# A change to a kernel

A Trainium2 kernel in raw Bass for eight cores. Each change is traced through the code before it is run; then its result is given, and at the end why.

## The inputs

From the reference program:

~~~python
D_MODEL = 1024
BATCH = 8
SEQ = 4096
DEPTH = 2
N_EVEN = (DEPTH + 1) // 2
N_ODD = DEPTH // 2
D_A = D_MODEL // 2
CONV_WIDTH = 31
CONV_PAD = CONV_WIDTH // 2
N_POOL = 4
POOL_WINDOWS = (2, 4, 8, 16)
D_B = D_MODEL // 2
G_POOL = D_B // N_POOL
N_FOURIER = 4
D_C = D_MODEL // 2
H_C = D_C // N_FOURIER
N_SGU = 4
D_D = D_MODEL // 2
H_D = D_D // N_SGU
CHUNK = 128
D_IN_EVEN = 2 * D_A + D_B
D_IN_ODD = D_C + 2 * D_D
D_MIX = D_A + D_B
D_FF = ((8 * D_MODEL // 3 + 255) // 256) * 256
EPS = 1e-6
kernel_name = "hybrid_conv_pool_fourier_sgu_encoder"
def setup_inputs(seed: int = 0) -> dict:
    key = jax.random.key(seed)
    ks = jax.random.split(key, 24)
    f32 = jnp.float32
    nrm = lambda k, shape, scale: jax.random.normal(k, shape, f32) * scale
    return {
        'x': jax.random.normal(ks[0], (BATCH, SEQ, D_MODEL), f32),
        'mix_norm_g': 1.0 + nrm(ks[1], (DEPTH, D_MODEL), 0.02),
        'ffn_norm_g': 1.0 + nrm(ks[2], (DEPTH, D_MODEL), 0.02),
        'ev_w_in': nrm(ks[3], (N_EVEN, D_MODEL, D_IN_EVEN), D_MODEL ** -0.5),
        'ev_conv_w': nrm(ks[4], (N_EVEN, CONV_WIDTH, D_A), CONV_WIDTH ** -0.5),
        'ev_conv_b': nrm(ks[5], (N_EVEN, D_A), 0.02),
        'ev_ln_g': 1.0 + nrm(ks[6], (N_EVEN, D_A), 0.02),
        'ev_ln_b': nrm(ks[7], (N_EVEN, D_A), 0.02),
        'ev_pool_w': nrm(ks[8], (N_EVEN, N_POOL, G_POOL, G_POOL), G_POOL ** -0.5),
        'ev_pool_scale': 1.0 + nrm(ks[9], (N_EVEN, N_POOL, G_POOL), 0.02),
        'ev_w_out': nrm(ks[10], (N_EVEN, D_MIX, D_MODEL), D_MIX ** -0.5),
        'od_w_in': nrm(ks[11], (N_ODD, D_MODEL, D_IN_ODD), D_MODEL ** -0.5),
        'od_fourier_w': nrm(ks[12], (N_ODD, N_FOURIER, H_C, H_C), H_C ** -0.5),
        'od_v_ln_g': 1.0 + nrm(ks[13], (N_ODD, N_SGU, H_D), 0.02),
        'od_v_ln_b': nrm(ks[14], (N_ODD, N_SGU, H_D), 0.02),
        'od_spatial_w': nrm(ks[15], (N_ODD, N_SGU, CHUNK, CHUNK), CHUNK ** -0.5),
        'od_spatial_b': 1.0 + nrm(ks[16], (N_ODD, N_SGU, CHUNK), 0.02),
        'od_w_out': nrm(ks[17], (N_ODD, D_MIX, D_MODEL), D_MIX ** -0.5),
        'ffn_w_gate': nrm(ks[18], (DEPTH, D_MODEL, D_FF), D_MODEL ** -0.5),
        'ffn_w_up': nrm(ks[19], (DEPTH, D_MODEL, D_FF), D_MODEL ** -0.5),
        'ffn_w_down': nrm(ks[20], (DEPTH, D_FF, D_MODEL), D_FF ** -0.5),
        'final_norm_g': 1.0 + nrm(ks[21], (D_MODEL,), 0.02),
    }
~~~

## The kernel

This version passes the check below. Parts that the changes do not touch are left out, as marked.

~~~python
import numpy as np
from contextlib import ExitStack
import concourse.bass as bass
import concourse.mybir as mybir
from concourse.bass_utils import run_bass_kernel_spmd
F32 = mybir.dt.float32
BF16 = mybir.dt.bfloat16
AF = mybir.ActivationFunctionType
ALU = mybir.AluOpType
S = 4096
D = 1024
DFF = 2816
# ... lines 13 to 15 left out
HJ = NJ // 2
# ... lines 17 to 19 left out
PH = 8
NB = S // PH
NG = 32
WINS = (2, 4, 8, 16)
PW = 261
ORDER = (3, 0, 1, 2)
# ... lines 26 to 39 left out
UP_OF = [GL.index((1, jp)) for up, jp in GL]
SUM_GU = [(3, 5, 2, ALU.add), (4, 3, 0, ALU.subtract), (5, 0, 5, ALU.subtract), (6, 1, 4, ALU.subtract)]
SUM_DN = [(3, 5, 0, ALU.subtract), (4, 2, 3, ALU.subtract), (5, 2, 5, ALU.subtract), (6, 1, 4, ALU.subtract)]
SUM_G = [(3, 5, 2, ALU.add), (4, 3, 0, ALU.subtract), (5, 0, 5, ALU.subtract), (6, 1, 4, ALU.subtract)]
SUM_H = [(3, 5, 0), (4, 2, 3), (5, 2, 5), (6, 1, 4)]
AHEAD = (1, 2)
PIECES = [[("d", up, d, kh) for d in range(nd) for up in range(2) for kh in range(2)] + [("w", j) for j in range(HJ)]
          for nd in AHEAD]
O_G, O_HT, O_SLOT, O_X = 0, 78848, 107520, 150528
O_XIN, O_HB, O_GBC, O_MISC = 183296, 195584, 199680, 207872
# ... lines 50 to 52 left out
O_XO0 = ([74752 + i * 4096 for i in range(6)] + [47424 + i * 4096 for i in range(4)] + [63808, 67904] +
         [i * 4096 for i in range(4)])
# ... lines 55 to 61 stand in the diff
for _s in range(NST):
    STREAM += [("d", up, d) for d in range(5) for up in range(2)] + [("s", 0), ("s", 1)]
    STREAM += [("w", PRD[p][1]) for p in DOWN]
AT = [(n + 2) % NSL for n in range(len(STREAM))]
AT[3:9] = [NSL, NSL + 1, 2, 0, NSL, 1]
BEFORE = [max([m for m in range(n) if AT[m] == AT[n]], default=-1) for n in range(len(STREAM))]
def item_of(st, g):
    return 19 * st + (g // 2 if g < 20 else g - 10)
def stream_places():
    at, nxt = {}, 5
    def more(place, done):
        nonlocal nxt
        at[place] = []
# ... lines 75 to 110 left out
class Event:
    def __init__(self, sem, step, value):
        self.sem, self.step, self.value, self.n = sem, step, value, 0
    def up(self, key):
# ... lines 115 to 120 stand in the diff
    def wait_ge(self, event, key):
        v = event.value[key] if self.counted else event.value.get(key, 0)
        if v > self.seen.get(id(event), 0):
            self.seen[id(event)] = v
            self.apart()
            self.held = event.sem, v
    def apart(self):
        if self.held is not None:
            self.eng.wait_ge(*self.held)
            self.held = None
    def carrying(self, operation):
        def issue(*args, **kw):
            held, self.held = self.held, None
            op = operation(*args, **kw)
            if held is not None:
                op._wait_ge(*held)
            return op
        return issue
# ... lines 139 to 143 left out
def make_consts():
# ... lines 145 to 149 left out
    edge = np.ones((4, 2, PH), dtype=np.float32)
# ... lines 151 to 165 left out
    sp = (32 * a[None, :] + b[:, None])
# ... lines 167 to 173 left out
IN_SHAPES = {
# ... lines 175 to 187 left out
    "gcs": [128, 2, 32, 128], "cs128": [128, 2, 128],
}
class Events:
    def __init__(self, es, nc, values):
        def event(name, step=1):
            return Event(es.enter_context(nc.semaphore(name)), step, values.setdefault(name, {}))
        def dma(name, n=None):
            return event(name, 16) if n is None else [event(name + str(i), 16) for i in range(n)]
        self.gain = dma("gain", 2)
# ... lines 197 to 199 left out
        self.pconsts = dma("pconsts")
        self.w_in = dma("w_in", 4)
# ... lines 202 to 207 stand in the diff
        self.y_in = self.c_in = dma("mixed_in", 4)
        self.xo = dma("xo", 10)
        self.xo_out = dma("xo_out", 16)
        self.slot = dma("slot", 5)
# ... lines 212 to 221 stand in the diff
        self.cv = event("cv")
        self.cs = event("cs")
# ... lines 224 to 233 left out
        self.sig = event("sig")
        self.pq = event("pq")
# ... lines 236 to 257 left out
        self.ln = event("ln")
# ... lines 259 to 270 left out
        self.fill = event("fill")
# ... lines 272 to 274 left out
        self.piece_p = event("piece_p")
# ... lines 276 to 279 left out
class Bufs:
    def __init__(self, nc, ps):
        base = (nc.sbuf_base + 31) // 32 * 32
        count = [0]
        def at(name, off, shape, dt):
            count[0] += 1
            return nc.alloc_sbuf_tensor_at("sb%d_%s" % (count[0], name), shape, dt, offset=base + off)
        end = [O_MISC]
        def misc(name, shape, dt):
            off = end[0]
            n = int(np.prod(shape[1:])) * (4 if dt is F32 else 2)
            end[0] += (n + 31) // 32 * 32
            return at(name, off, shape, dt)
        self.ps = ps
        self.ident = misc("ident", [128, 128], BF16)
        self.sel = misc("sel", [128, 128], BF16)
        self.pw = misc("pw", [128, 4, 128], BF16)
        self.evp = misc("evp", [128, NG, 3], F32)
        self.pscale = misc("pscale", [128, 4], F32)
        self.mask = misc("mask", [128, 16], F32)
        self.mhalf = misc("mhalf", [128, 4], F32)
        self.ss = misc("ss", [128, 8], F32)
        self.rs = misc("rs", [128, 8], F32)
        self.fss = misc("fss", [128, 8], F32)
        self.frs = misc("frs", [128, 8], F32)
# ... lines 305 to 310 stand in the diff
        self.hb3 = [at("hb", o, [128, D], BF16) for o in HB3]
        self.junk = at("junk", JUNK, [128, D], BF16)
        self.w_in0 = at("w_in0", 100544, [128, 8, 1536], BF16)
        self.hT0 = [at("hT", 125120 + i * 8192, [128, 8, 512], BF16) for i in range(2)]
        self.yTp = [at("yTp", o, [128, 4, PH, 256], BF16) for o in (0, 30720)]
        self.piece0 = [at("prep", 16384 + i * 7168, [128, 7, 512], BF16)[:] for i in range(2)]
        self.convv = at("convv", 47424, [128, NG * 5 * PH], F32)
        self.CW = [at("CW", o + i * 1280, [128, 5, 128], BF16)
                   for o, n in ((52544, 8), (141504, 6), (183296, 18)) for i in range(n)]
# ... lines 320 to 327 stand in the diff
        self.w_lo = at("w_lo", 62784, [128, 4, D], BF16)
        stt = at("stt", 66496, [128, 2 * NB], F32)
        self.stt = [[stt[:, 2 * b0 + i * n:2 * b0 + (i + 1) * n] for i in range(2)] for b0, n in zip(BLK0, BLKN)]
        t1 = at("t1", 70592, [128, 2, 2, BLKN[1]], F32)
        self.t1 = [at("t1", o, [128, 2, BLKN[1]], F32) for o in (100544, 102624, 104704)] + [t1[:, 0], t1[:, 1]]
        self.yTc = [at("yTc", o, [128, 4, PH, 256], BF16) for o in (123904, 150528)]
# ... lines 334 to 350 left out
        self.vln = at("vln", 111616, [128, 2, 512], F32)
        self.gcs = at("gcs", 115712, [128, 2, 32, 128], BF16)
# ... lines 353 to 358 left out
        self.A = [at("A", 78848 + i * 8192, [128, 32, 128], BF16) for i in range(2)]
# ... lines 360 to 374 left out
    def piece(self, l, k):
        if l == 0:
            return self.piece0[k % 2]
        return self.G[:, :, (10, 9, 8)[k % 4 % 3], :] if k < 12 else self.piece1[k % 2]
# ... lines 379 to 391 left out
def piece_buf(l, k):
    return k % 2 if l == 0 or k >= 12 else k % 4 % 3
def fourier_move(B, k, what, h, x):
    ps, b = B.ps, k % 8
# ... lines 396 to 402 left out
def sp_program(nc, counted, T, B, E):
    sp = Line(nc.sync, counted)
    dma = sp.behind(nc.sync.dma_start)
    x, xres, out = T["x"], T["xres"], T["out"]
    cdr, udr, ydr, gud, gus, wds = T["cdr"], T["udr"], T["ydr"], T["gud"], T["gus"], T["wds"]
# ... lines 408 to 431 left out
        dma(out=B.xin[k][:], in_=src).then_inc(*E.xin[k].up((n, pos)))
    def piece_store(l, k):
        it, buf, b = PIECES[l][k], B.piece(l, k), piece_buf(l, k)
        if it[0] == "w":
            dst = wds[l].rearrange("s p n -> p s n")[:, :, it[1] * 512:(it[1] + 1) * 512]
        else:
            dst = gud[l, it[1], it[2], it[3]].rearrange("p (s n) -> p s n", n=512)
        if l == 1 and k < 12:
            sp.wait_ge(E.piece_p, (l, k, 3))
        else:
            sp.wait_ge(E.piece_v, (l, k, 3))
        dma(out=dst, in_=buf).then_inc(*E.piece_out[b].up((l, k)))
    def xo_ld(l, t):
        k = XO[l][t]
# ... lines 446 to 452 stand in the diff
                sp.wait_ge(E.cv, (1, (1, 2, 5, 7)[t - 6]))
            if t == 23:
                sp.wait_ge(E.op, (0, 15))
            held = [n for n in range(t) if XO0[n] == k]
            if held:
                sp.wait_ge(E.xo_out[k], (0, held[-1]))
        else:
            src = nat(xres, t)
            if t == 0:
                sp.wait_ge(E.fp, ("a", 3, 28))
            if t >= 8:
                sp.wait_ge(E.xo_out[k], (1, t - 8))
            st = ORDER.index(t // 8)
            for i in (range(8) if st == 0 else (t % 8,)):
                sp.wait_ge(E.x_out[i], (0, st, i))
        dma(out=B.xo[l][k][:], in_=src).then_inc(*E.xo[t % 10].up((l, t)))
# ... lines 469 to 471 left out
        dma(out=perm(xres, t) if l == 0 else nat(xres, t), in_=B.xo[l][k][:]).then_inc(*E.xo_out[k].up((l, t)))
# ... lines 473 to 478 left out
    def u_load(tg):
# ... lines 480 to 482 left out
        sp.wait_ge(E.fill, "U")
# ... lines 484 to 486 left out
    dma(out=B.gain[0][:], in_=T["norm_g"][0]).then_inc(*E.gain[0].up(0))
# ... lines 488 to 490 left out
    for T_ in range(9):
        for j in range(4):
# ... lines 493 to 499 left out
            if u == 2:
                for o, i in ((B.convv, "ev_conv_v"), (B.mask, "mask"), (B.evp, "ev_vec"), (B.pscale, "ev_pscale"),
                             (B.edge, "edge")):
                    dma(out=o[:], in_=T[i]).then_inc(*E.consts.up(0))
# ... lines 504 to 522 left out
    def ln_step(hf, i):
        b0, v0, n = BLK0[hf], VO[hf], BLKN[hf]
        if 5 <= i < 18 and i % 4 == 1:
            c = (i - 5) // 4
            sp.wait_ge(E.silu_y, (hf, 8 * c + 7))
            for p in range(PH):
                dma(out=ydr.rearrange("(g h) p b -> p h g b", h=16)[p, :, 8 * c:8 * c + 8, b0:b0 + n],
# ... lines 530 to 536 left out
    for i in range(2 * NG + 2):
        if i == 8:
            piece_store(0, s)
            s += 1
# ... lines 541 to 548 stand in the diff
    dma(out=B.gain[0][:], in_=T["norm_g"][1]).then_inc(*E.gain[0].up(1))
    def slot_free(l, n):
        a, before = AT[n], BEFORE[n]
        if before < 0:
            if n == 0 and l == 0:
                sp.wait_ge(E.op, (0, 15))
            elif n == 0:
                sp.wait_ge(E.piece_out[1], (1, 17))
# ... lines 557 to 560 left out
        st, k = divmod(before, 19)
        if k < 12:
            sp.wait_ge(E.gu, (l, st, "P3", 2 * k + 1 if k < 10 else k + 10))
            if made_inline(l, before):
                sp.wait_ge(E.sum_out[a], (l, before))
        else:
            sp.wait_ge(E.dn, (l, st, DOWN[k - 12], 3))
    def load(l, n):
        a, it = AT[n], STREAM[n]
# ... lines 570 to 572 left out
        if it[0] == "d":
            v = B.weights(a)
            if it[2] < AHEAD[l]:
                if n < 4:
                    for h in range(2):
                        k = PIECES[l].index(("d", it[1], it[2], h))
                        sp.wait_ge(E.piece_out[piece_buf(l, k)], (l, k))
            else:
                m = STREAM.index(it)
                sp.wait_ge(E.sum_out[AT[m]], (l, m))
            for h in range(2):
                dma(out=v[:, h], in_=gud[l, it[1], it[2], h].rearrange("p (s n) -> p s n", n=512)
                    ).then_inc(*E.slot[a].up((l, n)))
        elif it[0] == "s":
            m = STREAM.index(it)
            sp.wait_ge(E.sum_out[AT[m]], (l, m))
            dma(out=B.single(a), in_=gus[l, it[1]]).then_inc(*E.slot[a].up((l, n)))
# ... lines 590 to 599 stand in the diff
            if t >= 3 and t + FAR[l] < NT:
                xo_ld(l, t + FAR[l])
# ... lines 602 to 610 stand in the diff
        load(l, 1)
        for n in (2, 3, 4):
            load(l, n)
    def ffn(l):
        nn = 2 * l + 1
        def sum_store(n):
            a, it = AT[n], STREAM[n]
            sp.wait_ge(E.wsum, (l, n))
            if it[0] == "s":
                dma(out=gus[l, it[1]], in_=B.single(a)).then_inc(*E.sum_out[a].up((l, n)))
            else:
                v = B.weights(a)
                for h in range(2):
                    dma(out=gud[l, it[1], it[2], h].rearrange("p (s n) -> p s n", n=512), in_=v[:, h]
# ... lines 625 to 631 left out
        def x_store(st, i):
            if l == 0:
                dst = group_rows(0, st, i)
                sp.wait_ge(E.acc, (l, st, "P3", i) if i < 4 else (l, st, "P4", i - 4))
            else:
                dst = nat(out, ORDER[st] * 8 + i)
# ... lines 638 to 649 left out
        for st in range(NST):
            for g in range(NJ + 1):
# ... lines 652 to 667 left out
                elif l == 0:
                    if g == 9:
                        sp.wait_ge(E.hb, (1, 31))
                        dma(out=B.gain[0][:], in_=T["norm_g"][2]).then_inc(*E.gain[0].up(2))
# ... lines 672 to 696 left out
        dma(out=cdr[t * 128:(t + 1) * 128, :], in_=B.cst[t % 4][:]).then_inc(*E.c_out[t % 4].up(("c", t)))
    def c_load(q):
# ... lines 699 to 701 left out
        if q == 0:
            for i in range(8):
# ... lines 704 to 710 stand in the diff
            u = 4 * T_ + j
# ... lines 712 to 721 left out
            if w % 4 == 2 and w > 2 and s < len(PIECES[1]):
                piece_store(1, s)
# ... lines 724 to 727 left out
    dma(out=B.gain[0][:], in_=T["norm_g"][3]).then_inc(*E.gain[0].up(3))
    sp.wait_ge(E.tr, (2, 31))
    dma(out=B.gain[1][:], in_=T["norm_g"][4]).then_inc(*E.gain[1].up(4))
# ... lines 731 to 735 left out
def pool_program(nc, counted, T, B, E):
    pool = Line(nc.gpsimd, counted)
    memset, dma = pool.behind(nc.gpsimd.memset), pool.behind(nc.gpsimd.dma_start)
    tensor_tensor, tensor_scalar = pool.carrying(nc.gpsimd.tensor_tensor), pool.carrying(nc.gpsimd.tensor_scalar)
    def root(n, pos):
# ... lines 741 to 746 left out
        tensor_scalar(out=B.rs[:, c], in0=B.ss[:, c], scalar1=float(EPS), scalar2=None, op0=ALU.add
# ... lines 748 to 750 left out
    def piece_load(l, k):
        it, buf, b = PIECES[l][k], B.piece(l, k), piece_buf(l, k)
        if k in (12, 13) and l == 1:
            pool.wait_ge(E.dn, (0, 3, "P4", 3))
        elif l == 1 and k < 12:
            st = 1 + k // 4
# ... lines 757 to 763 stand in the diff
            w = T["ffn_w_down"][l]
            r0, r1 = it[1] * 128, (it[1] + HJ) * 128
            pairs = [(buf[:, 0], w[r0:r0 + 128, 0:512]), (buf[:, 5], w[r0:r0 + 128, 512:1024]),
                     (buf[:, 1], w[r1:r1 + 128, 0:512]), (buf[:, 2], w[r1:r1 + 128, 512:1024])]
        else:
            pairs = raw_gu(T, l, it, buf)
        for o, i in pairs:
            dma(out=o, in_=i).then_inc(*E.piece[b].up((l, k)))
    def piece_sums(l, k):
        buf, b = B.piece(l, k), piece_buf(l, k)
        seq = SUM_DN if PIECES[l][k][0] == "w" else SUM_GU
        pool.wait_ge(E.piece[b], (l, k))
        for i, (o, x, y, op) in enumerate(seq):
            if i:
                pool.wait_ge(E.piece_p, (l, k, i - 1))
            tensor_tensor(out=buf[:, o], in0=buf[:, x], in1=buf[:, y], op=op).then_inc(*E.piece_p.up((l, k, i)))
    def load_inline(l, n):
        a, it = AT[n], STREAM[n]
        before = BEFORE[n]
        if before >= 0:
            pool.wait_ge(E.gu, (l, 0, "P3", 2 * before + 1))
            if made_inline(l, before):
                pool.wait_ge(E.sum_out[a], (l, before))
        elif l == 0:
            pool.wait_ge(E.op, (0, 31))
            if n in (3, 4):
# ... lines 790 to 796 stand in the diff
        if it[0] == "s":
            pairs = raw_gu(T, l, it, B.single(a).rearrange("p (s n) -> p s n", n=512))
        else:
            v = B.weights(a)
            pairs = raw_gu(T, l, it + (0,), v[:, 0]) + raw_gu(T, l, it + (1,), v[:, 1])
        for o, i in pairs:
            dma(out=o, in_=i).then_inc(*E.raw[a].up((l, n)))
    dma(out=B.ident[:], in_=T["ident"]).then_inc(*E.ident.up(0))
    memset(B.mhalf[:], -0.5).then_inc(*E.fill.up("mhalf"))
    memset(B.ones[:], 1.0).then_inc(*E.fill.up("ones"))
    wv = T["ev_w_in"].rearrange("(k p) n -> p k n", p=128)
    for kk in (0, 2, 4, 6):
        dma(out=B.w_in0[:, kk:kk + 2, 0:1024], in_=wv[:, kk:kk + 2, 0:1024]).then_inc(*E.w_in[0].up(0))
    pool.wait_ge(E.fill, "mhalf")
    root(0, 0)
    root(0, 1)
    dma(out=B.w_in0[:, :, 1024:1536], in_=wv[:, :, 1024:1536]).then_inc(*E.w_in[1].up(0))
    root(0, 2)
# ... lines 815 to 823 stand in the diff
        g = cwn
        if g >= NG:
            return
        cwn += 1
        if g == 0:
            pool.wait_ge(E.consts, 0)
# ... lines 830 to 836 stand in the diff
    s = 0
    for T_ in range(9):
        for j in range(4):
# ... lines 840 to 842 left out
            if u == 2:
                for o, i in ((B.sel, "sel"), (B.pw, "ev_pool_w"), (B.sbrow, "od_spatial_b")):
                    dma(out=o[:], in_=T[i]).then_inc(*E.pconsts.up(0))
            if u >= 4 and u % 3 == 1 and T_ < 8:
                piece_load(0, s)
# ... lines 848 to 851 left out
                build_cw()
# ... lines 853 to 872 stand in the diff
        for n in (2, 3, 4):
            if made_inline(l, n):
                load_inline(l, n)
    def ffn(l):
        nn = 2 * l + 1
        def final_root(st, i):
            c = slice(i, i + 1)
# ... lines 880 to 882 left out
            tensor_scalar(out=B.frs[:, c], in0=B.fss[:, c], scalar1=float(EPS), scalar2=None, op0=ALU.add
# ... lines 884 to 926 left out
    w1 = T["od_w_in"].rearrange("(k p) n -> p k n", p=128)
    run_out(0)
    ffn(0)
    def v_root(t):
# ... lines 931 to 934 left out
        tensor_scalar(out=B.vrs[:, k, :], in0=B.mv[:, t % 4, :, 1], scalar1=float(EPS), scalar2=None, op0=ALU.add
                      ).then_inc(*E.veps.up(t))
        pool.wait_ge(E.veps, t)
        tensor_tensor(out=B.vrs[:, k, :], in0=B.vrs[:, k, :], in1=B.mhalf[:], op=ALU.pow).then_inc(*E.vrs.up(t))
# ... lines 939 to 945 stand in the diff
        if t >= 6:
            pool.wait_ge(E.sgu, t - 6)
        tensor_tensor(out=vn[:], in0=vt[:], in1=B.vln[:, 1, :], op=ALU.add).then_inc(*E.vn.up(t))
    pool.wait_ge(E.dn, (0, 3, "P4", 3))
    dma(out=B.swT[:], in_=T["od_spatial_wT"]).then_inc(*E.sw.up(0))
# ... lines 951 to 957 stand in the diff
            u = 4 * T_ + j
# ... lines 959 to 965 left out
            if w % 4 == 0 and s < len(PIECES[1]):
                piece_load(1, s)
                s += 1
    pool.wait_ge(E.proj, ("v", 31))
    dma(out=B.w_out1[:], in_=T["od_w_out"].rearrange("(k p) n -> p k n", p=128)).then_inc(*E.w_out[2].up(0))
    run_out(1)
    ffn(1)
def pe_program(nc, counted, B, E):
    pe = Line(nc.tensor, counted)
    ps, mm = B.ps, pe.carrying(nc.tensor.matmul)
# ... lines 976 to 988 left out
    def ag(tg, c):
        k = 4 * tg + c
        b0 = (0, 2, 4)[k % 3]
# ... lines 992 to 1016 left out
    for T_ in range(9):
# ... lines 1018 to 1033 left out
    def conv(hf, g):
        b = cv_bank()
        n, b0 = BLKN[hf], BLK0[hf]
# ... lines 1037 to 1077 left out
    def lhs0(n):
        q, p = divmod(n, PH)
        hf, i = divmod(q, 2)
        bs = slice(i * 128, (i + 1) * 128)
        return [B.yTc[hf][:, c, p, bs] for c in range(4)] + [B.yTp[hf][:, g, p, bs] for g in range(4)]
    def lhs1(t):
        ts = slice(t * 128, (t + 1) * 128)
        return [B.yTf[h][:, ts] for h in range(4)] + [B.yTv[:, g, ts] for g in range(4)]
    def out_proj(l, t):
        b = (0, 2, 4)[t % 3]
        lhs, w = (lhs0(t), B.w_out0) if l == 0 else (lhs1(t), B.w_out1)
        if l == 0 and t in (0, 8):
            for c in range(4):
                pe.wait_ge(E.y_in[c], t // 8)
# ... lines 1092 to 1098 stand in the diff
                pe.wait_ge(*f_out(key))
        if t >= 3:
# ... lines 1101 to 1116 left out
    def ffn(l):
# ... lines 1118 to 1157 left out
        for st in range(NST):
            for g in range(NJ + 1):
                m = g - 1
                if g < NJ:
                    A, Bb, C = g % 2, 2 + g % 2, 4 + g % 2
# ... lines 1163 to 1286 left out
    def sgu(t):
        b = sgu_bank(E.gate, t)
        if t == 0:
            pe.wait_ge(E.sw, 0)
            pe.wait_ge(E.fill, "ones")
# ... lines 1292 to 1297 left out
    def m3_make(h):
        b = sgu_bank(E.m3, (h, 5))
        if h == 0:
            pe.wait_ge(E.dft, 0)
# ... lines 1302 to 1304 left out
    for T_ in range(1, 10):
# ... lines 1306 to 1341 left out
    def f_y(h, b0):
        b = fo_bank(("y", h, b0))
        if b0 == 0:
            for g0 in range(28, -4, -4):
                pe.wait_ge(*f_out(("a", h, g0)))
        A = B.A[h % 2]
        for i in range(2):
            f = b0 + i
# ... lines 1350 to 1352 left out
            op = mm(o, lhsT=A[:, fr, :], rhs=re, start=True, stop=f in (0, 16))
            if f not in (0, 16):
                im = B.m3[:, h, 2:4, :] if f < 16 else B.m3[:, h, 4:6, :]
                op = mm(o, lhsT=A[:, 16 + fr, :], rhs=im.rearrange("p s d -> p (s d)"), start=False, stop=True)
        op.then_inc(*E.fp.up(("y", h, b0)))
# ... lines 1358 to 1364 stand in the diff
            o = ps[:, b, i * 128:(i + 1) * 128]
            mm(o, lhsT=B.Y[:, b0 + i, 0:128], rhs=B.gcs[:, 0, b0 + i, :], start=True, stop=False)
            op = mm(o, lhsT=B.Y[:, b0 + i, 128:256], rhs=B.gcs[:, 1, b0 + i, :], start=False, stop=True)
        op.then_inc(*E.fp.up(("z", h, b0)))
# ... lines 1369 to 1372 left out
def act_program(nc, counted, B, E):
    act = Line(nc.scalar, counted)
    ps, activation = B.ps, act.carrying(nc.scalar.activation)
# ... lines 1376 to 1396 left out
    def tr_hT(n, pos, hT):
# ... lines 1398 to 1400 left out
        activation(out=hT[:, 4:8, cs], in_=psv[:, 4:8, :], func=AF.Copy).then_inc(*E.tr_a.up((n, pos)))
    def tr_top(n, pos):
# ... lines 1403 to 1408 left out
        elif n == 3 and pos == 0:
            act.wait_ge(E.piece_out[0], (1, 18))
        activation(out=B.hTs[:, 0 if ti < 4 else 5, :, cs], in_=psv[:, 0:4, :], func=AF.Copy
# ... lines 1412 to 1419 left out
    def pproj(tg, g):
        b = (4 * tg + g) % 6
        h, j = divmod(tg, 4)
        act.wait_ge(E.pp, (tg, g))
# ... lines 1424 to 1435 stand in the diff
    sq(0, 2)
    for T_ in range(9):
# ... lines 1438 to 1481 left out
    def ln_step(hf, i):
        if 1 <= i < 17:
            act.wait_ge(E.ln, (hf, i - 1))
# ... lines 1485 to 1621 left out
    def c_out(t):
# ... lines 1623 to 1626 left out
        activation(out=B.cst[t % 4][:], in_=ps[:, b, :], func=AF.Copy).then_inc(*E.c.up(t))
# ... lines 1628 to 1646 left out
    for T_ in range(1, 10):
# ... lines 1648 to 1667 left out
    for k, (what, h, x) in enumerate(FOURIER):
        if k % 2:
            out, src = fourier_move(B, k, what, h, x)
            act.wait_ge(E.fp, (what, h, x))
            activation(out=out, in_=src, func=AF.Copy).then_inc(*E.f_a.up((what, h, x)))
    run_out(1)
    ffn(1)
def dve_program(nc, counted, B, E):
    dve = Line(nc.vector, counted)
    ps = B.ps
    psv = ps[:, 6:8, :].rearrange("p b (c n) -> p (b c) n", n=128)
# ... lines 1679 to 1684 stand in the diff
        dve.wait_ge(E.gain[0], n)
# ... lines 1686 to 1691 left out
        scalar_tensor_tensor(out=B.hb(n, pos)[:], in0=x[:], scalar=B.rs[:, pos % 8:pos % 8 + 1], in1=B.gain[0][:],
                             op0=ALU.mult, op1=ALU.mult).then_inc(*E.hb.up((n, pos)))
    def tr_bottom(n, pos):
        ti = NORM[n][pos] % 8
        cs = slice(ti % 4 * 128, (ti % 4 + 1) * 128)
# ... lines 1697 to 1700 left out
        elif n == 3 and pos == 4:
            dve.wait_ge(E.piece_out[0], (1, 18))
# ... lines 1703 to 1711 left out
    def piece_sums(l, k):
        buf, b = B.piece(l, k), piece_buf(l, k)
        seq = SUM_DN if PIECES[l][k][0] == "w" else SUM_GU
        dve.wait_ge(E.piece[b], (l, k))
        for i, (o, x, y, op) in enumerate(seq):
            if i:
                dve.wait_ge(E.piece_v, (l, k, i - 1))
            tensor_tensor(out=buf[:, o], in0=buf[:, x], in1=buf[:, y], op=op).then_inc(*E.piece_v.up((l, k, i)))
    def u_gate(tg, c):
        k = 4 * tg + c
        b0 = (0, 2, 4)[k % 3]
        dve.wait_ge(E.sig, (tg, c))
        if tg >= 2:
            dve.wait_ge(E.u_out[tg % 2], tg - 2)
# ... lines 1726 to 1786 stand in the diff
    for T_ in range(9):
        for j in range(4):
# ... lines 1789 to 1792 left out
                u_gate(T_ - 1, j)
# ... lines 1794 to 1800 stand in the diff
                    piece_sums(0, s - 1)
# ... lines 1802 to 1807 stand in the diff
        tensor_scalar(out=B.pw[:, g, :], in0=B.pw[:, g, :], scalar1=B.pscale[:, g:g + 1], scalar2=None, op0=ALU.mult
                      ).then_inc(*E.pw.up(g))
    def conv_out(g, b):
        dve.wait_ge(E.cv, (1, g))
        tensor_scalar(out=B.U[:, g, VO[1]:VO[1] + BLKN[1]], in0=ps[:, b, 0:BLKN[1]], scalar1=B.evp[:, g, 0:1], scalar2=None,
                      op0=ALU.add).then_inc(*E.v_v.up((1, g)))
    def stat_end(hf):
# ... lines 1815 to 1817 left out
        tensor_tensor(out=var[:], in0=ps[:, b + 1, 0:BLKN[hf]], in1=var[:], op=ALU.subtract).then_inc(*E.var.up(hf))
# ... lines 1819 to 1822 left out
    def ln_step(hf, i):
# ... lines 1824 to 1833 left out
        tensor_tensor(out=t1, in0=B.U[:, 2 * i:2 * i + 2, VO[hf]:VO[hf] + n], in1=mean, op=ALU.subtract
                      ).then_inc(*E.ln.up((hf, i, "centred")))
        dve.wait_ge(E.ln, (hf, i, "centred"))
        tensor_tensor(out=t1, in0=t1, in1=inv, op=ALU.mult).then_inc(*E.ln.up((hf, i)))
    pq = pooling(1)
    cvn = 0
    step = 0
    for i in range(2 * NG + 2):
        if i < 2 * NG:
# ... lines 1843 to 1860 stand in the diff
        if i >= 37:
# ... lines 1862 to 1865 left out
    def out_proj(l, t):
# ... lines 1867 to 1869 left out
        dve.wait_ge(E.op, (l, t))
# ... lines 1871 to 1886 stand in the diff
                stt(nn, t - 26)
# ... lines 1888 to 1892 left out
    def ffn(l):
# ... lines 1894 to 1907 left out
        def addb(st, g, what, after, b):
# ... lines 1909 to 1911 left out
            tensor_tensor(out=x, in0=x, in1=ps[:, b, :], op=ALU.add).then_inc(*E.addb.up((l, st, g, what)))
        def g_free(st, g, jp):
# ... lines 1914 to 1920 stand in the diff
                if jp in (7, 8) and made_inline(l, 4):
# ... lines 1922 to 1926 left out
            elif l == 0 and jp >= 8:
                for k in range(4):
                    if (10, 9, 8)[k % 3] == jp:
                        dve.wait_ge(E.piece_out[k % 3], (1, 4 * (st - 1) + k))
        def mul(st, g, what, pos):
# ... lines 1932 to 1936 left out
            tensor_tensor(out=G[:, GP[pos], jp, :], in0=X[:, XSLOT[g, what], :], in1=X[:, XSLOT[GATE_OF[g], what], :],
                          op=ALU.mult).then_inc(*E.mul.up((l, st, g, what)))
        def mul4(st, g):
# ... lines 1940 to 1942 left out
            tensor_tensor(out=G[:, GP[1], jp, :], in0=X[:, XSLOT[GATE_OF[g], "x4"], :], in1=ps[:, g % 2, :],
                          op=ALU.mult).then_inc(*E.mul.up((l, st, g, "x4")))
# ... lines 1945 to 1959 left out
        def scale(st, i):
            x = X[:, 2 * i:2 * i + 2, :].rearrange("p a n -> p (a n)")
            dve.wait_ge(E.gain[1], 4)
# ... lines 1963 to 2050 left out
    def vnorm(t):
        c, k = t % 4, t % 8
        dve.wait_ge(E.vrs, t)
        for h in range(4):
            hs = slice(h * 128, (h + 1) * 128)
            tensor_scalar(out=B.vt[c][:, hs], in0=B.vt[c][:, hs], scalar1=B.mv[:, c, h, 0:1],
                          scalar2=B.vrs[:, k, h:h + 1], op0=ALU.subtract, op1=ALU.mult).then_inc(*E.vc.up((t, h)))
    def gate(t, b):
        dve.wait_ge(E.sgu, t)
        tensor_tensor(out=B.yTv[:, :, t * 128:(t + 1) * 128], in0=ps[:, b, :].rearrange("p (h q) -> p h q", h=4),
                      in1=B.uT[t // 4 % 2][:, :, t % 4 * 128:(t % 4 + 1) * 128], op=ALU.mult).then_inc(*E.gate.up(t))
    s = 12
    sgn = 0
    for T_ in range(1, 10):
# ... lines 2065 to 2093 left out
def program(values, counted):
    nc = bass.Bass("TRN2", target_bir_lowering=False)
    T = {}
    for name, shp in IN_SHAPES.items():
        T[name] = nc.dram_tensor(name, shp, F32, kind="ExternalInput").ap()
    T["out"] = nc.dram_tensor("out", [S, D], F32, kind="ExternalOutput").ap()
    for name, shp, dt in (("xres", [S, D], F32), ("cdr", [S, 512], BF16), ("udr", [512, PH, NB], BF16),
                          ("ydr", [512, PH, NB], BF16), ("gud", [2, 2, 5, 2, 128, 7 * 512], BF16),
                          ("gus", [2, 2, 128, 7 * 512], BF16), ("wds", [2, 7, 128, HJ * 512], BF16)):
        T[name] = nc.dram_tensor(name, shp, dt, kind="Internal").ap()
    with ExitStack() as es:
        ps = es.enter_context(nc.psum_tensor("ps", [128, 8, 512], F32))
        B = Bufs(nc, ps)
        E = Events(es, nc, values)
# ... lines 2108 to 2162 left out
~~~

## The check

Each version is built for the chip and then run in the instruction-level simulator with its race detector on. The run must end, and the outputs must be finite and agree with the reference within bounds. A version can fail by a data race, a semaphore race, a deadlock, NaN or inf, wrong values, a read of memory that it has not written, or a refusal by the build. The simulator fills memory that was never written with NaN and refuses most reads of bytes that still belong to an earlier tile.

## Change 1, to the kernel above

~~~diff
--- before.py
+++ after.py
@@ -55,7 +55,7 @@
 XO0 = [0, 1, 2, 3, 4, 5, 6, 7, 8, 9, 0, 1, 2, 3, 4, 5, 6, 7, 8, 9, 0, 10, 11, 12, 13, 14, 15, 6, 7, 8, 9, 0]
 XO = (XO0, [t % 8 for t in range(NT)])
 LN1 = ((0, 1, 2, 3), (4, 5, 6), (7, 8, 9), (10, 11, 12), (13, 14, 15), (16, 17, 18))
-PIECE_T = (6, 9, 12, 15, 18)
+LATE = 10
 FAR = (7, 4)
 BLK0, BLKN, VO = (0, 254), (254, 258), (0, 258)
 STREAM = []
@@ -115,6 +115,8 @@
         self.n += self.step
         self.value[key] = self.n
         return self.sem, self.step
+    def name(self, key):
+        self.value[key] = self.n
 class Line:
     def __init__(self, eng, counted):
         self.eng, self.counted, self.seen, self.held = eng, counted, {}, None
@@ -202,6 +204,7 @@
         self.w_out = dma("w_out", 3)
         self.piece = dma("piece", 3)
         self.piece_out = dma("piece_out", 3)
+        self.late_out = dma("late_out", 2)
         self.u_out = dma("u_out", 2)
         self.u_in = self.x = dma("rows_in", 8)
         self.y_out = self.c_out = dma("mixed_out", 4)
@@ -212,10 +215,9 @@
         self.raw = dma("raw", 5)
         self.sum_out = dma("sum_out", 5)
         self.x_out = dma("x_out", 8)
-        self.vln = dma("vln")
+        self.vln = self.gain[1]
         self.sw = dma("sw")
         self.dft = dma("dft")
-        self.twiddle = dma("twiddle")
         self.tr = event("tr")
         self.ag = event("ag")
         self.pp = event("pp")
@@ -305,6 +307,7 @@
         self.vrs = misc("vrs", [128, 8, 4], F32)
         self.sbrow = misc("sbrow", [1, 512], BF16)
         self.ones = misc("ones", [1, 128], BF16)
+        self.carry = misc("carry", [128, 4], F32)
         self.xin = [at("xin", O_XIN + i * 4096, [128, D], F32) for i in range(3)]
         self.gain = [at("gain", O_GBC + i * 4096, [128, D], F32) for i in range(2)]
         self.hb2 = [at("hb", o, [128, D], BF16) for o in HB2]
@@ -320,8 +323,8 @@
         self.tmp = [at("tmp", 62784 + i * 2048, [128, 512], F32) for i in range(2)]
         self.ucm = [at("ucm", 66880 + i * 4096, [128, 4, 512], BF16) for i in range(2)]
         self.edge = at("edge", 75072, [128, 4, 2, PH], F32)
-        self.Pq = [at("Pq", o, [128, 4, PH, PW], BF16) for o in (30720, 75328)]
-        self.Wt = [at("Wt", 92032 + i * 4256, [128, PH, 133], F32) for i in range(2)]
+        self.Pq = [at("Pq", o, [128, 4, PW, PH], BF16) for o in (30720, 75328)]
+        self.Wt = [at("Wt", 92032 + i * 4256, [128, 133 * PH], F32) for i in range(2)]
         self.U = at("U", 149696, [128, NG, NB + 4], BF16)
         self.vq = [at("vq", o, [128, BLKN[1]], BF16) for o in (140288, 140832, 106784, 182720)]
         self.w_out0 = at("w_out0", 107520, [128, 8, D], BF16)
@@ -446,7 +449,7 @@
         if l == 0:
             src = perm(x, t)
             if t == 0:
-                sp.wait_ge(E.pool, "end")
+                sp.wait_ge(E.pool, ("end", 1, 1))
             elif t == 6:
                 sp.wait_ge(E.cw, NG - 1)
             if t in (6, 7, 8, 9):
@@ -541,8 +544,8 @@
         if i >= 37:
             ln_step(0, step)
             step += 1
-        if i in (37, 38, 40, 42, 44, 46):
-            xo_ld(0, (37, 38, 40, 42, 44, 46).index(i))
+        if 49 <= i < 55:
+            xo_ld(0, i - 49)
     for t in range(6, 10):
         xo_ld(0, t)
     sp.wait_ge(E.cv, (1, 31))
@@ -590,10 +593,9 @@
         else:
             if n < 19:
                 for k in range(len(PIECES[l]) - 2, len(PIECES[l])):
-                    sp.wait_ge(E.piece_out[piece_buf(l, k)], (l, k))
+                    sp.wait_ge((E.late_out if l == 0 else E.piece_out)[piece_buf(l, k)], (l, k))
             dma(out=B.slot[a][:, 0:HJ * 512], in_=wds[l, it[1]]).then_inc(*E.slot[a].up((l, n)))
     def run_out(l):
-        nonlocal s
         for t in range(NT):
             if t >= 1:
                 xo_st(l, t - 1)
@@ -602,9 +604,6 @@
             if l == 0 and t < len(LN1):
                 for i in LN1[t]:
                     ln_step(1, i)
-            if l == 0 and t - 1 in PIECE_T:
-                piece_store(0, s)
-                s += 1
             if t == 16:
                 load(l, 0)
         xo_st(l, NT - 1)
@@ -704,7 +703,7 @@
                 sp.wait_ge(E.x_out[i], (0, 3, i))
         dma(out=B.ctm[q * 32:(q + 1) * 32, :, :], in_=view[q * 32:(q + 1) * 32, :, :]).then_inc(*E.c_in[q].up("c"))
     sp.wait_ge(E.dn, (0, 3, "P5", 3))
-    dma(out=B.vln[:], in_=T["od_vln"]).then_inc(*E.vln.up(0))
+    dma(out=B.vln[:], in_=T["od_vln"]).then_inc(*E.vln.up("vln"))
     s = 12
     for T_ in range(1, 10):
         for j in range(4):
@@ -757,7 +756,7 @@
             if k % 4 < 3:
                 pool.wait_ge(E.dn, (0, st - 1, "P4", 3))
         if k >= 2 and (l == 0 or k >= 14):
-            pool.wait_ge(E.piece_out[b], (l, k - 2))
+            pool.wait_ge((E.late_out if l == 0 and k - 2 >= LATE else E.piece_out)[b], (l, k - 2))
         elif l == 1 and k % 4 == 3 and k < 12:
             pool.wait_ge(E.piece_out[b], (l, k - 3))
         if it[0] == "w":
@@ -790,7 +789,7 @@
                 for t in range(21, 32):
                     pool.wait_ge(E.xo_out[XO0[t]], (0, t))
                 for k in (13, 14):
-                    pool.wait_ge(E.piece_out[k % 2], (0, k))
+                    pool.wait_ge(E.late_out[k % 2], (0, k))
                 pool.wait_ge(E.hb, (1, 7))
         else:
             pool.wait_ge(E.op, (1, 31))
@@ -815,9 +814,8 @@
     memset(B.U[:, :, 0:2], 0.0)
     memset(B.U[:, :, NB + 2:NB + 4], 0.0).then_inc(*E.fill.up("U"))
     for i in range(2):
-        memset(B.Wt[i][:], 0.0).then_inc(*E.fill.up("Wt"))
-        memset(B.Pq[i][:, :, :, 0:3], 0.0)
-        memset(B.Pq[i][:, :, :, 259:PW], 0.0).then_inc(*E.fill.up("Pq"))
+        memset(B.Pq[i][:, :, 0:3, :], 0.0)
+        memset(B.Pq[i][:, :, 259:PW, :], 0.0).then_inc(*E.fill.up("Pq"))
     cwn = 0
     def build_cw():
         nonlocal cwn
@@ -830,7 +828,6 @@
         if g == 14:
             pool.wait_ge(E.hb, (0, 31))
             pool.wait_ge(E.tr, (0, 31))
-            pool.wait_ge(E.u, (7, 3))
         tensor_tensor(out=B.CW[g][:].rearrange("p o (f h) -> p (o f) h", h=16),
                       in0=B.convv[:, g * 40:(g + 1) * 40].unsqueeze(2).to_broadcast([128, 40, 16]),
                       in1=B.mask[:].unsqueeze(1).to_broadcast([128, 40, 16]), op=ALU.mult).then_inc(*E.cw.up(g))
@@ -853,20 +850,27 @@
     wo = T["ev_w_out"].rearrange("(k p) n -> p k n", p=128)
     while cwn < NG:
         build_cw()
-        if cwn == 24:
+        if cwn == 28:
+            pool.wait_ge(E.u, (7, 3))
             pool.wait_ge(E.u_out[0], 6)
             dma(out=B.w_lo[:], in_=wo[:, 4:8, :]).then_inc(*E.w_out[0].up(0))
     pool.wait_ge(E.pp, (7, 3))
     dma(out=B.w_out0[:, 0:4, :], in_=wo[:, 0:4, :]).then_inc(*E.w_out[1].up(0))
-    piece_load(0, s)
-    s += 1
+    def piece_store(k):
+        it, b = PIECES[0][k], piece_buf(0, k)
+        pool.wait_ge(E.piece_p, (0, k, 3))
+        dma(out=T["wds"][0].rearrange("s p n -> p s n")[:, :, it[1] * 512:(it[1] + 1) * 512], in_=B.piece(0, k)
+            ).then_inc(*E.late_out[b].up((0, k)))
+    piece_load(0, LATE)
+    pool.wait_ge(E.ln, (0, 12))
+    for k in range(LATE, len(PIECES[0])):
+        if k + 1 < len(PIECES[0]):
+            piece_load(0, k + 1)
+        piece_sums(0, k)
+        piece_store(k)
     def run_out(l):
-        nonlocal s
         nn = 2 * l + 1
         for t in range(NT):
-            if l == 0 and t in PIECE_T[:-1]:
-                piece_load(0, s)
-                s += 1
             if t >= 25:
                 root(nn, t - 25)
         root(nn, 7)
@@ -939,7 +943,7 @@
     def v_affine(t):
         vt, vn = B.vt[t % 4], B.vn[t % 6]
         if t == 0:
-            pool.wait_ge(E.vln, 0)
+            pool.wait_ge(E.vln, "vln")
         pool.wait_ge(E.vc, (t, 3))
         tensor_tensor(out=vt[:], in0=vt[:], in1=B.vln[:, 0, :], op=ALU.mult).then_inc(*E.vg.up(t))
         pool.wait_ge(E.vg, t)
@@ -951,7 +955,7 @@
     for o, i in ((B.f32, "f32"), (B.cs128, "cs128"), (B.fw, "od_fourier_w")):
         dma(out=o[:], in_=T[i]).then_inc(*E.dft.up(0))
     for i in range(2):
-        dma(out=B.gcs[:, i], in_=T["gcs"][:, i]).then_inc(*E.twiddle.up(0))
+        dma(out=B.gcs[:, i], in_=T["gcs"][:, i]).then_inc(*E.dft.up(0))
     s = 12
     for T_ in range(1, 10):
         for j in range(4):
@@ -1092,7 +1096,11 @@
             if t == 0:
                 pe.wait_ge(E.w_out[1], 0)
                 pe.wait_ge(E.folded, 7)
-                pe.wait_ge(E.pool, "end")
+                pe.wait_ge(E.pool, ("end", 0, 1))
+            else:
+                pe.wait_ge(E.pool, ("end", 1, 0))
+        if (l, t) == (0, 16):
+            pe.wait_ge(E.pool, ("end", 1, 1))
         if l == 1 and t == 0:
             pe.wait_ge(E.w_out[2], 0)
             for key in FOURIER[-2:]:
@@ -1358,7 +1366,7 @@
     def f_z(h, b0):
         b = fo_bank(("z", h, b0))
         if (h, b0) == (0, 0):
-            pe.wait_ge(E.twiddle, 0)
+            pe.wait_ge(E.dft, 0)
         for y in (b0, b0 + 2):
             pe.wait_ge(*f_out(("y", h, y)))
         for i in range(4):
@@ -1424,12 +1432,12 @@
         if j == 0:
             act.wait_ge(E.fill, "Pq")
         P = B.Pq[h]
-        op = activation(out=P[:, g, 2 * j:2 * j + 2, 3:259], in_=ps[:, b, :].rearrange("c (p b) -> c p b", p=2),
-                        func=AF.Copy)
+        op = activation(out=P[:, g, 3:259, 2 * j:2 * j + 2].rearrange("c b p -> c p b"),
+                        in_=ps[:, b, :].rearrange("c (p b) -> c p b", p=2), func=AF.Copy)
         op.then_inc(*E.pq.up((tg, g)))
         if j == 3 and h == 0:
             act.wait_ge(E.pq, (tg, g))
-            activation(out=B.Pq[1][:, g, :, 0:3], in_=P[:, g, :, 256:259], func=AF.Copy
+            activation(out=B.Pq[1][:, g, 0:3, :], in_=P[:, g, 256:259, :], func=AF.Copy
                        ).then_inc(*E.pq.up((tg, g, "edge")))
     sq(0, 0)
     sq(0, 1)
@@ -1679,6 +1687,7 @@
     tensor_tensor, tensor_scalar = dve.carrying(nc.vector.tensor_tensor), dve.carrying(nc.vector.tensor_scalar)
     scalar_tensor_tensor = dve.carrying(nc.vector.scalar_tensor_tensor)
     tensor_copy, reciprocal = dve.carrying(nc.vector.tensor_copy), dve.carrying(nc.vector.reciprocal)
+    tensor_tensor_scan = dve.carrying(nc.vector.tensor_tensor_scan)
     bn_stats, bn_aggr = dve.carrying(nc.vector.bn_stats), dve.carrying(nc.vector.bn_aggr)
     def stt(n, pos):
         x = B.x_of(n, pos)
@@ -1726,61 +1735,60 @@
         tensor_tensor(out=B.ucm[tg % 2][:, c, :], in0=B.tmp[k % 2][:], in1=ps[:, b0, :], op=ALU.mult
                       ).then_inc(*E.u.up((tg, c)))
     steps = [0]
-    def pooled(key=None):
+    def pooled():
         steps[0] += 1
-        return E.pool.up(steps[0] if key is None else key)
+        return E.pool.up(steps[0])
     def pool_ops(h, r, g):
         o0, o1 = ((3, 130), (130, 258))[r] if h == 0 else ((2, 130), (130, 259))[r]
-        n, base = o1 - o0, o0 - 2
-        P = B.Pq[h][:, g, :, base:base + n + 4]
-        c, lo, hi = slice(1, n + 3), slice(0, n + 2), slice(2, n + 4)
-        dst = 0
-        A = P
-        def add(o, a, b):
-            tensor_tensor(out=B.Wt[dst][:, o[0], o[1]], in0=A[:, a[0], a[1]], in1=A[:, b[0], b[1]], op=ALU.add
-                          ).then_inc(*pooled())
+        n, f0, w = o1 - o0, PH * o0, WINS[g]
+        pre = w // 2 if (h, r) == (0, 0) and g else 0
+        P, Wt = B.Pq[h][:, g], B.Wt[r]
+        tokens = P.rearrange("c b p -> c (b p)")
+        first, length = f0 - pre, PH * n + pre
+        W = Wt[:, PH - pre:PH + PH * n]
+        comes, goes = (tokens[:, first + d:first + d + length] for d in (w // 2 - 1, -1 - w // 2))
+        last = PH + PH * (127 if h == 0 else 128) - 1
         for j in range(4):
             dve.wait_ge(E.pq, (4 * h + j, g))
         dve.wait_ge(E.pq, (3, g, "edge"))
-        dve.wait_ge(E.fill, "Wt")
         if steps[0]:
             dve.wait_ge(E.pool, steps[0])
-        add((slice(1, 8), c), (slice(0, 7), c), (slice(1, 8), c))
-        add((slice(0, 1), c), (slice(7, 8), lo), (slice(0, 1), c))
+        if g == 0:
+            tensor_tensor(out=W, in0=comes, in1=tokens[:, first - 1:first - 1 + length], op=ALU.add
+                          ).then_inc(*pooled())
+        else:
+            before = 0.0 if (h, r) == (0, 0) else B.carry[:, g:g + 1] if r == 0 else B.Wt[0][:, last:last + 1]
+            tensor_tensor_scan(W, comes, goes, before, ALU.add, ALU.subtract).then_inc(*pooled())
         yield
-        for lev in range(g):
-            dve.wait_ge(E.pool, steps[0])
-            A = B.Wt[dst]
-            dst = 1 - dst
-            s = 1 << lev
-            if s < 4:
-                add((slice(s, 8 - s), c), (slice(0, 8 - 2 * s), c), (slice(2 * s, 8), c))
-            add((slice(0, s), c), (slice(8 - s, 8), lo), (slice(s, 2 * s), c))
-            add((slice(8 - s, 8), c), (slice(8 - 2 * s, 8 - s), c), (slice(0, s), hi))
-            yield
-        W = B.Wt[dst][:, :, 0:n + 4]
         dve.wait_ge(E.pool, steps[0])
-        for e_, hr, i in ((0, (0, 0), 2), (1, (1, 1), 130)):
+        if g and (h, r) == (0, 1):
+            tensor_copy(out=B.carry[:, g:g + 1], in_=Wt[:, PH + PH * n - 1:PH + PH * n]).then_inc(*pooled())
+        for e_, hr, i in ((0, (0, 0), 0), (1, (1, 1), 128)):
             if (h, r) == hr:
                 dve.wait_ge(E.consts, 0)
-                tensor_tensor(out=W[:, :, i:i + 1], in0=W[:, :, i:i + 1], in1=B.edge[:, g, e_, :].unsqueeze(2),
-                              op=ALU.mult).then_inc(*pooled())
+                at = slice(PH + PH * i, PH + PH * (i + 1))
+                tensor_tensor(out=Wt[:, at], in0=Wt[:, at], in1=B.edge[:, g, e_, :], op=ALU.mult
+                              ).then_inc(*pooled())
                 dve.wait_ge(E.pool, steps[0])
-        def out(y, b0, i0, m, key=None):
-            scalar_tensor_tensor(out=B.yTp[y][:, g, :, b0:b0 + m], in0=W[:, :, i0:i0 + m], scalar=1.0 / WINS[g],
-                                 in1=P[:, :, i0:i0 + m], op0=ALU.mult, op1=ALU.subtract).then_inc(*pooled(key))
+        def out(y, b0, i0, m):
+            scalar_tensor_tensor(out=B.yTp[y][:, g, :, b0:b0 + m],
+                                 in0=Wt[:, PH + PH * i0:PH + PH * (i0 + m)].rearrange("c (b p) -> c p b", p=PH),
+                                 scalar=1.0 / w, in1=P[:, o0 + i0:o0 + i0 + m, :].rearrange("c b p -> c p b"),
+                                 op0=ALU.mult, op1=ALU.subtract).then_inc(*pooled())
         if h == 0:
-            out(0, o0 - 3, 2, n)
+            out(0, o0 - 3, 0, n)
         elif r == 0:
-            out(0, 255, 2, 1)
-            out(1, 0, 3, n - 1)
+            out(0, 255, 0, 1)
+            out(1, 0, 1, n - 1)
         else:
-            out(1, o0 - 3, 2, n, "end" if g == 3 else None)
+            out(1, o0 - 3, 0, n)
     def pooling(h):
-        for r in range(2):
-            for g in range(4):
+        for g in range(4):
+            for r in range(2):
                 yield from pool_ops(h, r, g)
                 yield
+                if g == 3:
+                    E.pool.name(("end", h, r))
     stt(0, 0)
     stt(0, 1)
     s = 0
@@ -1794,7 +1802,7 @@
             if T_ >= 5:
                 if T_ == 5 and j == 0:
                     pq = pooling(0)
-                for _ in range(2 if T_ < 8 else 1):
+                if T_ < 8:
                     next(pq, None)
             if u >= 4 and u % 3 == 1 and T_ < 8:
                 if s > 0:
@@ -1802,6 +1810,7 @@
                 s += 1
     for _ in pq:
         pass
+    piece_sums(0, s - 1)
     for g in range(4):
         dve.wait_ge(E.consts, 0)
         dve.wait_ge(E.pconsts, 0)
@@ -1843,18 +1852,11 @@
             if i >= NG and i % NG % 3:
                 conv_out(i - NG, cvn % 4)
             cvn += 1
-        if i < 34:
+        if i < 22 or i >= 38:
             next(pq, None)
-        if i in (10, 20):
-            next(pq, None)
-        if i == 2:
-            piece_sums(0, s - 1)
-            s += 1
         if 20 <= i < 28:
             cvn += 1
         if i == 34:
-            for _ in pq:
-                pass
             stat_end(0)
         if i == 36:
             stat_root(0)
@@ -1871,16 +1873,12 @@
         tensor_tensor(out=xo[:], in0=xo[:], in1=ps[:, b:b + 2, :].rearrange("p b n -> p (b n)"), op=ALU.add
                       ).then_inc(*E.opj.up((l, t)))
     def run_out(l):
-        nonlocal s
         nn = 2 * l + 1
         for t in range(NT):
             if l == 0 and t < len(LN1):
                 for i in LN1[t]:
                     ln_step(1, i)
             out_proj(l, t)
-            if l == 0 and t in PIECE_T:
-                piece_sums(0, s - 1)
-                s += 1
             if t >= 27:
                 tr_bottom(nn, t - 27)
             if t >= 26:
@@ -1914,7 +1912,7 @@
             if st == 0 and l == 0:
                 if jp == 0:
                     for k in (13, 14):
-                        dve.wait_ge(E.piece_out[k % 2], (0, k))
+                        dve.wait_ge(E.late_out[k % 2], (0, k))
                 for t in ((23, 24, 25, 26, 27, 28, 21, 22) if jp == 0 else (29, 30) if jp == 1 else (31,) if jp == 7 else ()):
                     dve.wait_ge(E.xo_out[XO0[t]], (0, t))
             if st == 0:
~~~

### Trace

1. The hunks, in order.
- `LATE = 10` replaces `PIECE_T`; `Event.name` records the current count.
- `late_out` (2 semaphores) is new; `vln` becomes `gain[1]`; `twiddle` goes.
- `carry` [128,4] F32 is new; `Pq` becomes [4, PW, PH], `Wt` flat 133*8.
- SP: `xo_ld(0,0)` waits `("end",1,1)`; loads move to i = 49..54; late "w" waits use `late_out`; the five late stores go; `vln` has a new key.
- Pool: `late_out` waits; `Wt` memsets go; `u (7,3)` moves from g == 14 to before `w_lo`, at cwn 28; pieces 10..14 are loaded, summed and stored on Pool; gcs signals `dft`.
- PE: the "end" wait is split over t = 0, 8, 16; `f_z` waits `dft`.
- ACT: transposed writes to `Pq`.
- DVE: pooling by `tensor_tensor_scan`, g outer and r inner; fewer `next` calls; late sums go; `late_out` in `g_free`.

2. `name` copies `self.n` without an increment. `pooling` names `("end",h,r)` on the resume after the final yield. Only pooling raises `E.pool`, so n is then still the count after the g = 3 item. Does each generator get that last resume? An item has 2 yields, a half 8 items, so 16 yields and 17 resumes. Half 0 gets 12 in T_ 5..7, then `for _ in pq: pass` drains it. Half 1 gets 22 for i < 22 and ends at i = 16. All four names exist.

3. Space. The printed misc entries sum to 3584 B; `carry` adds 32, ending at 207872 + 3616 = 211488 plus base. The Trainium skill puts usable space near 208 KiB, 212992 B, which leaves 1504 B before the base. `Pq` stays 4*261*8*2 = 16704 B (30720..47424 and 75328..92032). `Wt` stays 4256 B each, ending at 100544, where `t1` begins. The increase is 32 B on a passing layout.

4. Scan arithmetic. State is (comes + state) - goes, with comes at t + w/2 - 1 and goes at t - 1 - w/2, so W[t] covers t-w/2..t+w/2-1. The old tree gave t-1..t and then A[t-s]+A[t+s], for w = 4 t-2..t+1: the same window. First trip, h = 0, r = 0, g = 3: f0 = 24, pre = 8, first = 16. Goes starts at 7, comes at 23, both in the zero pad 0..23, and state 0 is right. W starts at `Wt[:, 0]`, and token f0 lands at index 8.

5. Joins. r = 1 starts from `Wt[0][last]`: for h = 0, 8 + 1016 - 1, the last token of b 126; for h = 1, 8 + 1024 - 1. Does the edge multiply corrupt it? In (0,0) it changes indices 8..15 only. Half 1 starts from `carry`, copied in (0,1) from index 8 + 1024 - 1, b 254. Its first token is Pq[1] column 2, b 255, and goes begins at token 7, column 0, b 253. Columns 0..2 come from the ACT "edge" copy of Pq[0] columns 256..258, which `E.pq (3,g,"edge")` awaits. Last trip, h = 1, r = 1: f0 = 1040, length 1032, comes ends at 2079 of 2088, inside the zeroed pad 259..260. W ends at 1040 of 1064. Nothing unwritten is read, so the dropped `Wt` memsets are not needed.

6. DVE hazards. The Trainium skill warns that back-to-back DVE instructions do not make a read-after-write safe. Each item waits `steps[0]` before its scan, after the scan and after the edge multiply. The copy to `carry` has no wait before `out`, but both only read `Wt`, and the next item waits for both. Outputs run b 0..126, 127..254, 255 plus 1..127 of half 1, then 128..256 of half 1's range exclusive: n = 127, 128, 128, 129, total 512. Operands are SBUF at partition 0, with fp32 scan output and an fp32 [128,1] initial.

7. Overlap of `yTp[1]` (30720..47104) with `Pq[0]`. Writing g = 0 covers 30720..34816, inside Pq[0] group 0 (to 34896). Group 1 touches the tail of group 0 and group 1. Could ACT still be reading Pq[0] for its edge copy? That copy is awaited for the same g, and half 0 reads of all groups precede by `steps`. Ordered.

8. PE. t 0..7 read b 0..127 of yTp[0], written by (0,0) and (0,1): `("end",0,1)` suffices. t = 8 reads b 128..255, and b 255 comes from (1,0), awaited. t = 16 awaits (1,1). Column 255 being written while t < 8 reads columns up to 127 touches other bytes. `xo` slots lie over Pq[1], `edge` and `Wt`; SP waits (1,1) at t = 0 before all of them.

9. Removed `u (7,3)` at g == 14. CW 14..31 lies at 183296..206336, over xin, hb and gain; `hb (0,31)` and `tr (0,31)` remain. What used u is tmp and ucm at 62784.., overlaid by `w_lo` to 70976, and that wait now precedes its DMA along with `u_out[0]`. Would cwn skip 28? The loop's build condition is left out, but the passing code needed cwn to pass 24 in that while loop, and build counts are unchanged.

10. Piece counts. PIECES[0] has 4 + 11 = 15. Loads at u = 4, 7, .., 31 make 10 (k 0..9). DVE sums 0..8 in the loop and 9 after draining; SP stores 9 at i == 8. Pool takes 10..14. Load 10 waits `piece_out[0] (0,8)`, load 11 `piece_out[1] (0,9)`, loads 12..14 `late_out`. So no older `piece[b]` wait by DVE is still open when the count rises. Sums wait i-1 each, and the store waits sum 3.

11. Is the early part of `wds` still ordered before SP's reads? SP waits late_out 13 and 14. Their issue follows Pool's waits on stores 8 and 9, which stand behind 4..7 through the alternating buffer chain, so the order holds transitively. On `late_out[0]`, 12 is issued after 10 is complete and 14 after 12; the count is unambiguous, as the Trainium skill asks for DMAs sharing a semaphore.

12. Deadlock. Pool waits `ln (0,12)`; all CW, `w_lo` and `w_out0` work is issued before it. DVE's ln steps need conv, folding and piece 9, none waiting on later Pool work in the printed lines. Pool's later duty includes pieces 10..14, the roots at t >= 25 and the inline loads.

13. `gain[1]`: vln makes 16, key 4 makes 32, both from SP. Could key 4 be issued before Pool's vln wait? SP first finishes the piece stores of layer 1, whose loads Pool issues across the loop holding `v_affine`; the exact placing is left out. Key 4 also waits `tr (2,31)`. `dft` key 0 becomes 80; both PE waits take the full count. Harmless.

14. Forecast: no step found a fault. The riskiest access is the scan reading `carry` and neighbouring tokens across halves; `dve.wait_ge(E.pool, steps[0])` with the `"edge"` wait closes it. Remaining doubt is in unseen uses of renamed keys and the scan's build rules. A pass is expected.

Verdict before the run: it passes the check (chance of passing: 80 in 100).

### Result

The version passed the check. It also gave the right result on a Trainium2 chip.

## Why change 1 passed

A near version failed with a data race:

~~~text
RaceCondition: Single-core race (core 0)
WRITE(sb82_w_lo_124) without proper synchronization with prior op READ(sb68_tmp_110) which is DVE instruction #115, but this WRITE is only synchronized with DVE instructions through #113. The current op is SDMA packets on SWDGE queue 0 (qPoolDynamic) engines 0,1,2,3,4,5,6,7,8,9,10,11,12,13,14,15 (#49 on engine 0).
Prior Instruction I-17833 : DVE TensorTensor wait:S[sig]>=30 out=[dt.bfloat16@sb70_ucm_112_set+512:[[2048, 128], [1, 512]]] in=[dt.float32@sb68_tmp_110_set:[[512, 128], [1, 512]], dt.float32@ps_set+2048:[[4096, 128], [1, 512]]] op=AluOpType.mult  update:S[u]++1
[cut]
~~~

From that version to this one:

~~~diff
--- before.py
+++ after.py
@@ -852,4 +852,5 @@
         build_cw()
         if cwn == 28:
+            pool.wait_ge(E.u, (7, 3))
             pool.wait_ge(E.u_out[0], 6)
             dma(out=B.w_lo[:], in_=wo[:, 4:8, :]).then_inc(*E.w_out[0].up(0))
~~~

The most fragile spot is the Pool load of `B.w_lo`. That buffer covers 62784 to 70976, so it lies over both `tmp` slots (62784 to 66880) and `ucm[0]` (66880 to 70976). `pool.wait_ge(E.u_out[0], 6)` shows that the tg 6 store out of `ucm[0]` is complete, but not that the tg 7 gates are. The four tg 7 gates write `ucm[1]`, but still read `tmp`.

Before the change `build_cw` held `pool.wait_ge(E.u, (7, 3))` at `g == 14`, ahead of the load on the same queue. The change removes it there. This version puts it ahead of the `u_out` wait and the DMA at `cwn == 28`. If `E.u` rises only in `u_gate`, key (7, 3) is 32, and DVE's last `tmp` read is then complete.

The near version differs by that one line. Its message names the pair: a write of `sb82_w_lo_124` against DVE #115 reading `sb68_tmp_110`, synchronized only through #113. `wait:S[sig]>=30` is k = 29, gate (7, 1), reading `tmp[1]` at 64832 to 66880.

The deciding rule comes from the code's offsets and the message: a load over reused bytes last read by another engine's instruction needs waits that cover that reader, and here the tg 6 store of the neighbouring `ucm[0]` does not. No chip run of the near version is shown.

The trace in hindsight. The forecast was right. Step 9 decided it: it saw the wait leave `g == 14`, placed `tmp` and `ucm` under `w_lo`, and found the wait again before the DMA. Step 14 named the scan as the riskiest access instead.

Step 6 is false in "255 plus 1..127 of half 1, then 128..256 of half 1's range exclusive": `out(1, 0, 1, n - 1)` writes 0..126 and `out(1, o0 - 3, 0, n)` writes 127..255. Its counts 127, 128, 128, 129 and total 512 hold.

Steps 9, 10, 12 and 13 leaned partly on left-out lines. The simulator pass settles their build, deadlock and ordering doubts for that check; the chip run shows right values there.

To carry over. When a wait moves from one place on a queue to a later one, list every buffer under the next load on that queue, and check that the remaining waits cover the last reader of each, not just of the one whose store is awaited.
